# A change to a kernel

A Trainium2 kernel in Tile. Each change is traced through the code before it is run; then its result is given, and at the end why.

## The inputs

From the reference program:

~~~python
D_MODEL = 1024
BATCH = 1
SEQ = 1024
DEPTH = 1
D_MIX = D_MODEL
NSA_HEADS = 8
NSA_KV_GROUPS = 2
NSA_HEAD_DIM = 64
NSA_HPG = NSA_HEADS // NSA_KV_GROUPS
CMP_BLOCK = 32
CMP_STRIDE = 16
CMP_HIDDEN = 256
SLC_BLOCK = 64
SLC_TOPK = 8
WINDOW = 512
FORCE_SCORE = 1e4
GLA_HEADS = 4
GLA_DK = 64
GLA_DV = 128
GLA_GATE_RANK = 16
GLA_TAU = 16.0
GLA_CHUNK = 64
ROPE_THETA = 500000.0
ROT_DIM = NSA_HEAD_DIM // 4
D_FF = 2816
CONV_W = 3
EPS = 1e-6
Q_BLOCK = 64
NEG = -1e30
NSA_Q_W = NSA_HEADS * NSA_HEAD_DIM
NSA_KV_W = NSA_KV_GROUPS * NSA_HEAD_DIM
GLA_QK_W = GLA_HEADS * GLA_DK
GLA_V_W = GLA_HEADS * GLA_DV
IN_SPLITS = [NSA_Q_W, 6 * NSA_KV_W, 3 * NSA_HEADS, GLA_QK_W, GLA_QK_W, GLA_V_W, GLA_GATE_RANK, GLA_V_W]
D_IN = sum(IN_SPLITS)
kernel_name = 'hymba_nsa_gla_convffn_block'
_drawn_inputs = setup_inputs
def setup_inputs(seed: int = 0) -> dict:
    key = jax.random.key(seed)
    ks = jax.random.split(key, 24)
    L = DEPTH
    def nrm(k, shape, scale):
        return jax.random.normal(k, shape, jnp.float32) * scale
    def gain(k, shape):
        return 1.0 + 0.05 * jax.random.normal(k, shape, jnp.float32)
    cmp_in = CMP_BLOCK * NSA_HEAD_DIM
    return {
        'x': nrm(ks[0], (BATCH, SEQ, D_MODEL), 1.0),
        'attn_norm': gain(ks[1], (L, D_MODEL)),
        'w_in': nrm(ks[2], (L, D_MODEL, D_IN), D_MODEL ** -0.5),
        'nsa_q_norm': gain(ks[3], (L, NSA_HEAD_DIM)),
        'nsa_k_norm': gain(ks[4], (L, 3, NSA_HEAD_DIM)),
        'cmp_pos_k': nrm(ks[5], (L, CMP_BLOCK, NSA_HEAD_DIM), 0.1),
        'cmp_pos_v': nrm(ks[6], (L, CMP_BLOCK, NSA_HEAD_DIM), 0.1),
        'cmp_w1_k': nrm(ks[7], (L, cmp_in, CMP_HIDDEN), cmp_in ** -0.5),
        'cmp_w2_k': nrm(ks[8], (L, CMP_HIDDEN, NSA_HEAD_DIM), CMP_HIDDEN ** -0.5),
        'cmp_w1_v': nrm(ks[9], (L, cmp_in, CMP_HIDDEN), cmp_in ** -0.5),
        'cmp_w2_v': nrm(ks[10], (L, CMP_HIDDEN, NSA_HEAD_DIM), CMP_HIDDEN ** -0.5),
        'gla_w_gate2': nrm(ks[11], (L, GLA_GATE_RANK, GLA_QK_W), GLA_GATE_RANK ** -0.5),
        'gla_b_gate': nrm(ks[12], (L, GLA_QK_W), 0.1),
        'gla_out_norm': gain(ks[13], (L, GLA_DV)),
        'w_out': nrm(ks[14], (L, D_MIX, D_MODEL), D_MIX ** -0.5),
        'ffn_norm': gain(ks[15], (L, D_MODEL)),
        'w_up': nrm(ks[16], (L, D_MODEL, 2 * D_FF), D_MODEL ** -0.5),
        'conv_w': nrm(ks[17], (L, CONV_W, 2 * D_FF), CONV_W ** -0.5),
        'conv_b': nrm(ks[18], (L, 2 * D_FF), 0.02),
        'w_down': nrm(ks[19], (L, D_FF, D_MODEL), D_FF ** -0.5),
    }
def setup_inputs(seed=0):
    import zlib
    import numpy as np
    out = dict(_drawn_inputs(seed))
    spreads = {}
    factors = {'nsa_q_norm': 8.0,
     'nsa_k_norm': 8.0,
     'cmp_pos_k': 8.0,
     'cmp_pos_v': 2.749,
     'gla_b_gate': 3.028,
     'conv_b': 4.15,
     'gla_out_norm': 2.921}
    for name, (base, spread) in spreads.items():
        noise = np.random.default_rng([zlib.crc32(name.encode()), seed]).standard_normal(out[name].shape)
        drawn = base * np.exp(spread * noise) if base else spread * noise
        out[name] = __import__('jax').numpy.asarray(drawn.astype(out[name].dtype))
    for name, factor in factors.items():
        out[name] = (out[name] * factor).astype(out[name].dtype)
    return out
~~~

## The kernel

This version passes the check below. Parts that the changes do not touch are left out, as marked.

~~~python
import numpy as np
from contextlib import ExitStack
import concourse.bass as bass
import concourse.tile as tile
from concourse import mybir
F = mybir.dt.float32
R = mybir.dt.float32r
I32 = mybir.dt.int32
AF = mybir.ActivationFunctionType
OP = mybir.AluOpType
X = mybir.AxisListType.X
PSUM = bass.MemoryType.PSUM
DRAM = bass.MemoryType.DRAM
S, D = 1024, 1024
NT, NK = 8, 8
EPS = 1e-6
# ... lines 17 to 23 stand in the diff
def body(tc, I, out, tap=lambda name, ap: None):
    nc = tc.nc
    V, A, P, T, SY = nc.vector, nc.scalar, nc.gpsimd, nc.tensor, nc.sync
    es = ExitStack()
    def pool(stack, name, bufs=1, space=None, side=None):
        kw = {} if space is None else {"space": space}
        if side:
            kw["side"] = side
        if space is not DRAM:
            kw["reuse_waits"] = "tile"
        return stack.enter_context(tc.tile_pool(name=name, bufs=bufs, **kw))
    con = pool(es, "con")
    dr = pool(es, "dr", space=DRAM)
    def const(name, shape, dt=F, eng=None):
        t = con.tile(shape, dt, name=name)
        (eng or SY).dma_start(t, I[name])
        return t
    def hi_of(dst, src, scale=1.0):
        A.activation(dst, src, AF.Copy, scale=scale)
    def lo_of(dst, src, hi, eng=None):
        (eng or V).tensor_sub(dst, src, hi.bitcast(F))
    def rsqrt(pl, dst, src, mul, n):
        a = pl.tile([128, n], F, name="rs_a", tag="rs_a", bufs=3)
        u = pl.tile([128, n], F, name="rs_u", tag="rs_u", bufs=3)
        ti = pl.tile([128, n], I32, name="rs_i", tag="rs_i", bufs=3)
        V.tensor_scalar(a, src, mul, EPS, op0=OP.mult, op1=OP.add)
        V.tensor_scalar(ti, a.bitcast(I32), 1, None, op0=OP.logical_shift_right)
        V.tensor_scalar(dst.bitcast(I32), ti, -1.0, 1597463007.0, op0=OP.mult, op1=OP.add)
        for _ in range(3):
# ... lines 53 to 60 stand in the diff
    q_d = dr.tile([NT, 128, 8, 128], R, name="q_d")
    ls_d = dr.tile([NT, 128, 256], F, name="ls_d")
    def split(dst_h, dst_l, src, eng=None):
        hi_of(dst_h, src)
        lo_of(dst_l, src, dst_h, eng)
    sW = ExitStack()
    wpool = pool(sW, "wpool", 12)
    rawp = pool(sW, "rawp", 4)
    xtp = pool(sW, "xtp", XB)
    def w_load(src, n, eng=None):
        raw = rawp.tile([128, 512], F, name="wraw")
        SY.dma_start(raw[:, :n], src)
        hi = wpool.tile([128, 512], R, name="whi")
        lo = wpool.tile([128, 512], R, name="wlo")
        split(hi[:, :n], lo[:, :n], raw[:, :n], eng or P)
        return hi[:, :n], lo[:, :n]
    def x_load(src):
        xt = []
        for i in range(2):
            xt.append(xtp.tile([128, 2, 4, 128], R, name="xt"))
            P.dma_start(xt[i], src[i])
        return xt
    def zmm(ps, xt, W):
        for k in range(NK):
            wh, wl = W[k]
            x = xt[k // 4][:, :, k % 4]
            T.matmul(ps, x[:, 0], wh, start=(k == 0), stop=False)
            T.matmul(ps, x[:, 0], wl, start=False, stop=False)
            T.matmul(ps, x[:, 1], wh, start=False, stop=(k == NK - 1))
    s1 = ExitStack()
    nsa = pool(s1, "nsa")
    kst = nsa.tile([128, 2, 4, S], R, name="kst")
    Vst = nsa.tile([128, NT, 4, 128], R, name="Vst")
    kcT = nsa.tile([128, 2, 2, 64], R, name="kcT")
    Vc = nsa.tile([64, 2, 128], R, name="Vc")
    gate = nsa.tile([128, NT, 24], F, name="gate")
    rxh = nsa.tile([128, NT], F, name="rxh")
    rx8 = nsa.tile([128, NT], F, name="rx8")
    with ExitStack() as sp:
        cc = pool(sp, "cc")
        def cconst(name, shape, dt=F):
# ... lines 102 to 114 stand in the diff
            for i, z in enumerate(zs):
                sq = c2.tile([128, n, 64], F, name=f"nsq{n}", tag="nsq")
                A.activation(sq, z, AF.Square)
                V.tensor_reduce(ss[:, i * n:(i + 1) * n], sq, axis=X, op=OP.add)
            rr = c2.tile([128, m], F, name=f"nrr{m}", bufs=2)
            rsqrt(c2, rr, ss, 1.0 / 64, m)
            return [rr[:, i * n:(i + 1) * n] for i in range(len(zs))]
        def rope_gain(z, n, rr, gain_b, cs, eng=P):
            V.tensor_tensor(z, z, rr[:, :, None].to_broadcast([128, n, 64]), op=OP.mult)
            eng.tensor_tensor(z, z, gain_b, op=OP.mult)
            cosb = cs[:, 0:1].to_broadcast([128, n, 8])
            sinb = cs[:, 1:2].to_broadcast([128, n, 8])
# ... lines 127 to 132 left out
            eng.tensor_tensor(z[:, :, 8:16], m[:, 2], m[:, 3], op=OP.add)
        def evac(t, zq, qpass):
            n = 8 if qpass else 4
            r = rx[:, t:t + 1]
            z = c2.tile([128, 8, 64], F, name="zqk", bufs=4)[:, :n]
            A.activation(z, zq[:, :n * 64].rearrange("p (h d) -> p h d", d=64), AF.Copy, scale=r)
            if not qpass:
                vv = c2.tile([128, 4, 64], F, name="vv")
                V.tensor_scalar(vv, zq[:, 256:].rearrange("p (h d) -> p h d", d=64), r, None, op0=OP.mult)
                split(Vst[:, t, :, 0:64], Vst[:, t, :, 64:128], vv)
            return z
        def heads(t, z, rr, qpass):
            n = 8 if qpass else 4
            rope_gain(z, n, rr, hgain[:, 0:8] if qpass else hgain[:, 8:12], rope[:, t], V if t % 2 else P)
            comb = c2.tile([128, 8, 2, 64], R, name="comb", bufs=2)
            if qpass:
                split(comb[:, :, 0], comb[:, :, 1], z)
                qst = c2.tile([128, 8, 128], R, name="qst", bufs=2)
# ... lines 151 to 157 stand in the diff
                if i == 0 or qpass:
                    A.activation(dst, trp, AF.Copy)
                else:
                    V.tensor_copy(dst, trp)
            if qpass:
                A.dma_start(q_d[t].bitcast(F), qst.bitcast(F))
        def pair(t, z, qpass, kept=[]):
            kept.append((t, z))
            if len(kept) == 2:
                for (tt, zz), rr in zip(kept, norms([z for _, z in kept], 8 if qpass else 4)):
                    heads(tt, zz, rr, qpass)
                kept.clear()
        with ExitStack() as sx:
# ... lines 171 to 175 left out
            wah = wap.tile([128, NK, NA], R, name="wah")
            wal = wap.tile([128, NK, NA], R, name="wal")
            WA = [(wah[:, k], wal[:, k]) for k in range(NK)]
            xts = {}
            def x_first(t, eng):
                raw = xr_p.tile([128, NK, 128], F, name="xraw")
                SY.dma_start(raw, I["xT"][t])
                sq = xr_p.tile([128, NK, 128], F, name="xsq", bufs=1)
                A.activation(sq, raw, AF.Square)
                eng.tensor_tensor(raw, raw, again[:, :, None].to_broadcast([128, NK, 128]), op=OP.mult)
                xt = []
                for i in range(2):
# ... lines 188 to 211 stand in the diff
                V.tensor_scalar(kcvc[:, t], ps[:, :256], rx[:, t:t + 1], None, op0=OP.mult)
                V.tensor_scalar(gl[:, t], ps[:, 256:NA], rx[:, t:t + 1], None, op0=OP.mult)
                zq = zp.tile([128, 512], F, name="z")
                zmm(zq, xt, WC)
                for i in range(2):
                    A.dma_start(x_d[t, i].bitcast(F), xt[i].bitcast(F))
                pair(t, evac(t, zq, False), False)
            V.tensor_scalar(rxh, rx, 0.5, None, op0=OP.mult)
            V.tensor_scalar(rx8, rx, 0.125, None, op0=OP.mult)
        cp = pool(sp, "cp", 1)
        wg2 = cconst("wg2", [17, 256])
        cgain = cconst("cgain", [128, 64])
        ropec = cconst("ropec", [128, 2, 8])
        pe = cconst("pe", [128, 2, 2, 8])
        w2 = cconst("w2", [128, 2, 2, 64])
        P.tensor_scalar(hgain[:, 0:8], hgain[:, 0:8], -0.125, 1.0, op0=OP.mult, op1=OP.mult)
        def compress(kv):
            w1s = []
            for i in range(4):
                w1s.append(cp.tile([128, 4, 256], F, name="w1", bufs=4))
                SY.dma_start(w1s[i], I["w1"][kv, i])
# ... lines 233 to 239 stand in the diff
                for g in range(2):
                    for par in range(2):
                        V.tensor_copy(T2[par * 64:(par + 1) * 64, :, g, hf * 32:(hf + 1) * 32],
                                      src[g * 64:(g + 1) * 64, :, :, par])
            h1 = pp.tile([128, 512], F, name="h1", bufs=2)
            for half in range(2):
                tb = cp.tile([128, 8, 2, 64], F, name="tb", bufs=2)
                for g in range(2):
                    (P if half else V).tensor_tensor(tb[:, :, g], T2[:, :, g, half:half + 64],
                                                     pe[:, kv, half][:, :, None].to_broadcast([128, 8, 64]), op=OP.add)
                for r in range(8):
                    j = half * 8 + r
# ... lines 252 to 258 stand in the diff
            V.tensor_copy(geT, trp[:, :256].rearrange("p (c n) -> p c n", c=2))
            for c in range(2):
                T.matmul(h1[:, 256:320], geT[:, c], w2[:, kv, c], start=(c == 0), stop=(c == 1),
                         skip_group_check=True)
            cr = cp.tile([128, 1, 64], F, name="cr")
            V.tensor_copy(cr[:, 0], h1[:, 256:320])
            ch = cp.tile([128, 2, 64], R, name="ch")
            cl = cp.tile([128, 2, 64], R, name="cl")
            if kv == 0:
# ... lines 268 to 274 stand in the diff
                split(ch[:, 0], cl[:, 0], cr[:, 0])
                for g in range(2):
# ... lines 277 to 299 stand in the diff
            A.activation(ab, ab, AF.Ln, bias=1.0)
# ... lines 301 to 306 stand in the diff
            xt = x_load(x_d[t])
            zq = zp.tile([128, 512], F, name="z")
            zmm(zq, xt, WC)
            pair(t, evac(t, zq, True), True)
    with ExitStack() as sp:
        ap1 = pool(sp, "ap1", 1)
        ac = pool(sp, "ac")
        def aconst(name, shape, dt=F):
            t = ac.tile(shape, dt, name=name)
            SY.dma_start(t, I[name])
# ... lines 317 to 325 left out
        P.tensor_scalar(ogain, ogain, 0.5, 1.0, op0=OP.mult, op1=OP.mult)
        pg = pool(sp, "pg", 1, PSUM)
        pT = pool(sp, "pT", 2, PSUM)
        pO = pool(sp, "pO", 1, PSUM)
        pS = pool(sp, "pS", 2, PSUM)
        gp = pool(sp, "gp", 1)
        g2 = pool(sp, "g2", 1)
        a2 = pool(sp, "a2", 2)
        def attention(t, groups=(0, 1)):
# ... lines 335 to 337 left out
            if 0 in groups:
                cmask = a2.tile([128, 64], F, name="cmask")
                SY.dma_start(cmask, I["cmask"][t])
                qst = a2.tile([128, 8, 128], R, name="qst")
                P.dma_start(qst, q_d[t])
                kept[t] = cmask, qst
            cmask, qst = kept[t]
            for g in groups:
# ... lines 346 to 348 left out
                def soft(h, n, kcols, mask, Pt, sc):
                    m = 3e38
                    for c in range(0, n, 512):
                        e = min(n, c + 512)
                        ps = pS.tile([128, 512], F, name="S")
                        for i in range(2):
                            T.matmul(ps[:, :e - c], qst[:, h], kcols(i, c, e), start=(i == 0), stop=(i == 1))
                        m2 = a2.tile([128, 1], F, name="m", bufs=8)
                        V.tensor_tensor_reduce(Pt[:, c:e], ps[:, :e - c], mask[:, c:e], 1.0, m, op0=OP.add,
                                               op1=OP.min, accum_out=m2)
                        m = m2
                    A.activation(Pt, Pt, AF.Exp, bias=m, scale=-1.0, accum_out=sc)
                def pv(n, get, Vt):
# ... lines 362 to 387 stand in the diff
                    hs = a2.tile([128, 66], F, name="hs", bufs=1)
                    V.tensor_scalar(hs[:, 1:65], Pc[:, 0], rs[:, 0:1], None, op0=OP.mult)
                    for h in range(1, 4):
                        V.scalar_tensor_tensor(hs[:, 1:65], Pc[:, h], rs[:, h:h + 1], hs[:, 1:65],
                                               op0=OP.mult, op1=OP.add)
                    bs = a2.tile([128, 16], F, name="bs")
                    V.tensor_reduce(bs, hs[:, 1:65].rearrange("p (j i) -> p j i", i=4), axis=X, op=OP.add)
                    V.tensor_tensor(bs[:, 1:16], bs[:, 1:16], hs[:, 4:64:4], op=OP.add)
                    V.tensor_tensor(bs, bs, bforce[:, t - 4], op=OP.max)
                    V.tensor_tensor(bs, bs, bcaus[:, t - 4], op=OP.min)
                    m8 = a2.tile([128, 8], F, name="m8")
                    V.max(m8, bs)
# ... lines 400 to 406 stand in the diff
                    P.tensor_scalar(smask[:, t * 128:nk], wmask[:, 512:640], 1.0, 1.0, op0=OP.mult, op1=OP.mult)
# ... lines 408 to 447 stand in the diff
            W1 = []
            for k in range(4):
                hi, lo = w_load(I["wGo"][p, k], 512)
                for i in range(2):
                    W1.append((hi[:, i * 256:(i + 1) * 256], lo[:, i * 256:(i + 1) * 256]))
            return W0, W1
        def bank(name, tag="gc", bufs=GC):
            return pg.tile([128, 512], F, name=name, tag=tag, bufs=bufs)
        def gla_z(p, t, W0, W1):
            xt = x_load(x_d[t])
            r = rx[:, t:t + 1]
            z0 = bank("z0", "gz", GZ)
            zmm(z0, xt, W0)
            qk = g2.tile([128, 512], F, name="qk", bufs=2)
            A.activation(qk[:, 0:128], z0[:, 0:128], AF.Copy, scale=rx8[:, t:t + 1])
            A.activation(qk[:, 128:], z0[:, 128:], AF.Copy, scale=r)
            z1 = bank("z1", "gz", GZ)
            zmm(z1[:, :256], xt, W1)
            th = g2.tile([128, 256], F, name="th")
            A.activation(th, z1[:, :256], AF.Tanh, scale=rxh[:, t:t + 1])
            gs = g2.tile([128, 256], F, name="gs", bufs=2)
            A.activation(gs, z1[:, :256], AF.Copy, scale=r)
            V.scalar_tensor_tensor(gs, th, 1.0, gs, op0=OP.add, op1=OP.mult)
            P.tensor_tensor(gs, gs, ogain, op=OP.mult)
            return qk, gs
        def gla(p, t, qk, gs):
            b = t % 2
            v = qk[:, 256:512]
            ls = g2.tile([128, 128], F, name="ls", bufs=2)
            SY.dma_start(ls, ls_d[t, :, p * 128:(p + 1) * 128])
            cu = bank("cu")
            T.matmul(cu[:, 0:128], cum[:, 0], ls, start=True, stop=True)
            T.matmul(cu[:, 128:256], cum[:, 1], ls, start=True, stop=True)
            T.matmul(cu[:, 256:258], ls, dsel, start=True, stop=True, skip_group_check=True)
            E = g2.tile([128, 258], F, name="E")
            A.activation(E, cu[:, :258], AF.Exp)
            E2 = g2.tile([128, 128], F, name="E2")
            A.activation(E2, cu[:, :128], AF.Exp, scale=-1.0)
            dec = E[:, 256:258]
            qh = g2.tile([128, 128], F, name="qh")
            kh = g2.tile([128, 128], F, name="kh")
            kt = g2.tile([128, 128], F, name="kt")
            P.tensor_tensor(qh, qk[:, 0:128], E[:, 0:128], op=OP.mult)
            P.tensor_tensor(kh, qk[:, 128:256], E2, op=OP.mult)
            P.tensor_tensor(kt, qk[:, 128:256], E[:, 128:256], op=OP.mult)
            tr = bank("tr")
            T.transpose(tr[:, 0:128], qh, ident)
# ... lines 495 to 505 stand in the diff
            if t:
                P.tensor_scalar(Sm, St[:, p], dec[:, 0:1], 1.0, op0=OP.mult, op1=OP.mult)
                T.matmul(o[:, :256], qT[:, 0], Sm, start=True, stop=False, skip_group_check=True)
            for h in range(2):
                T.matmul(o[:, h * 128:(h + 1) * 128], AT[b][:, h], v[:, h * 128:(h + 1) * 128], start=(t == 0),
                         stop=True, skip_group_check=True)
            if t < NT - 1:
                kv = bank("kv")
                T.matmul(kv[:, :256], kt, v, start=True, stop=True)
                for h in range(2):
                    hs = slice(64 * h, 64 * h + 64)
                    fs = slice(128 * h, 128 * h + 128)
                    V.scalar_tensor_tensor(St[hs, p, fs], St[hs, p, fs], dec[hs, 1:2], kv[hs, fs],
                                           op0=OP.mult, op1=OP.add)
            osq = g2.tile([128, 2, 128], F, name="osq", bufs=1)
            ov = o[:, :256].rearrange("p (h c) -> p h c", h=2)
            A.activation(osq, ov, AF.Square)
            ss = g2.tile([128, 2], F, name="ss")
            V.tensor_reduce(ss, osq, axis=X, op=OP.add)
            ro = g2.tile([128, 2], F, name="ro")
            rsqrt(g2, ro, ss, 1.0 / 128, 2)
# ... lines 527 to 530 left out
            tr2 = bank("tr2")
            for h in range(2):
                T.transpose(tr2[:, h * 128:(h + 1) * 128], og[:, h], ident)
            gT = g2.tile([128, 2, 2, 128], R, name="gT")
            split(gT[:, 0], gT[:, 1], tr2[:, :256].rearrange("p (h c) -> p h c", h=2))
            A.dma_start(mix_d[t, 1, :, :, 2 * p:2 * p + 2].bitcast(F), gT.bitcast(F))
        kept = {}
        units = [(t, g) for t in range(NT) for g in range(2)]
# ... lines 539 to 550 left out
                gla_step(gi)
                gi += 1
            with tc.high_priority(1200):
                attention(t, (g,))
            done += c
        while gi < 17:
            gla_step(gi)
# ... lines 558 to 602 stand in the diff
        cb = fc.tile([128, 2 * NJ], F, name="cb")
        SY.dma_start(cw, I["cw"])
        SY.dma_start(cb, I["cb"])
# ... lines 606 to 621 stand in the diff
                us.append(pu.tile([128, S], F, name="u"))
            for hf in range(2):
# ... lines 624 to 632 stand in the diff
                c = 2 * j + b
                A.activation(y, u, AF.Identity, bias=cb[:, c:c + 1], scale=cw[:, c, 2:3])
                V.scalar_tensor_tensor(y[:, 1:], u[:, :S - 1], cw[:, c, 1:2], y[:, 1:], op0=OP.mult, op1=OP.add)
                V.scalar_tensor_tensor(y[:, 2:], u[:, :S - 2], cw[:, c, 0:1], y[:, 2:], op0=OP.mult, op1=OP.add)
                ys.append(y)
            A.activation(ys[0], ys[0], AF.Silu)
            V.tensor_tensor(ys[1], ys[0], ys[1], op=OP.mult)
            ah = ap_.tile([128, S], R, name="ah")
            al = ap_.tile([128, S], R, name="al")
# ... lines 642 to 644 left out
            raw = wp.tile([128, D], F, name="wdraw", bufs=1)
            SY.dma_start(raw, I["wD"][j])
            dh = wp.tile([128, D], R, name="wdhi", bufs=4)
            dl = wp.tile([128, D], R, name="wdlo", bufs=4)
            hi_of(dh, raw)
            lo_of(dl, raw, dh, P)
            dws[j] = (dh, dl)
        def down(js, last):
            for t in range(NT):
                for hf in range(2):
                    sl = slice(hf * 512, hf * 512 + 512)
                    ts = slice(t * 128, t * 128 + 128)
                    p = pd.tile([128, 512], F, name="pd")
                    n = 0
                    for j in js:
                        (a, al), (w, wl) = acts[j], dws[j]
# ... lines 661 to 669 stand in the diff
            for j in js:
                up(j)
            if prev:
                down(prev, False)
            prev = js
        down(prev, True)
    es.close()
_OUTS = [((S, D), "float32")]
def _constants():
    f = np.float32
    C = {"ident": np.eye(128, dtype=f)}
    i = np.arange(128)
    L = np.zeros((2, 128, 128), f)
    sp, s = i[:, None], i[None, :]
    L[0] = ((sp <= s).astype(f) - (sp <= 63)) / 16.0
    L[1] = (sp > s) / 16.0
    C["cum"] = np.ascontiguousarray(L.transpose(1, 0, 2))
    C["dsel"] = np.stack([(i <= 63) / 16.0, np.ones(128) / 16.0], 1).astype(f)
    C["caus_i"] = (sp <= s).astype(np.int32)
    half = 8
    inv = (500000.0 ** (-np.arange(half, dtype=np.float64) / half)).astype(f)
    pos = np.arange(S, dtype=f)
    ang = (pos[:, None] * inv[None, :]).astype(f).astype(np.float64)
    cs = np.stack([np.cos(ang), np.sin(ang)], 1).astype(f)
    C["rope"] = np.ascontiguousarray(cs.reshape(8, 128, 2, 8).transpose(1, 0, 2, 3))
# ... lines 695 to 700 left out
    wm[:, :128] = np.where(s > sp, 0.0, BIG)
    wm[:, 512:] = np.where(s <= sp, 0.0, BIG)
    C["wmask"] = wm
    q = np.arange(S).reshape(8, 128).T
# ... lines 705 to 714 left out
def prep(inputs):
# ... lines 716 to 719 left out
    g = {"q": (0, 512), "kc": (512, 640), "vc": (640, 768), "ks": (768, 896), "vs": (896, 1024),
         "kw": (1024, 1152), "vw": (1152, 1280), "gate": (1280, 1304), "gq": (1304, 1560), "gk": (1560, 1816),
# ... lines 722 to 724 left out
    I = {"x": c(x)}
    I["xT"] = c(x.T.reshape(8, 128, 8, 128).transpose(2, 1, 0, 3))
    I["wA"] = c(cols("kc", "vc", "glr", "gate").reshape(4, 2, 128, NA).transpose(0, 2, 1, 3))
    gq, gk, gv, go = cols("gq"), cols("gk"), cols("gv"), cols("gout")
# ... lines 729 to 736 left out
    hg = np.stack([qg] * 8 + [kg[1]] * 2 + [kg[2]] * 2)
# ... lines 738 to 746 left out
    wu = a["w_up"][0].reshape(8, 128, 2, 22, 128)
# ... lines 748 to 767 left out
~~~

## The check

Each version is built for the chip and then run in the instruction-level simulator with its race detector on. The run must end, and the outputs must be finite and agree with the reference within bounds. A version can fail by a data race, a semaphore race, a deadlock, NaN or inf, wrong values, a read of memory that it has not written, or a refusal by the build. The simulator fills memory that was never written with NaN and refuses most reads of bytes that still belong to an earlier tile. Tile gives a tile its slot at its first write; tiles of one tag take their slots in the order in which the code first writes them, while other ready work may be reordered; a deadlock over slots is found when the kernel is built.

## Change 1, to the kernel above

~~~diff
--- before.py
+++ after.py
@@ -17,7 +17,11 @@
 NA = 296
 NJ = 22
 LEAD = 0.8
+HG = 2
 XB = 3
+HF = 10
+TK = 3
+TC = 1
 GC = 2
 GZ = 1
 BIG = 1e30
@@ -53,8 +57,8 @@
             V.scalar_tensor_tensor(u, dst, -0.5, dst, op0=OP.mult, op1=OP.mult)
             V.tensor_tensor(u, u, a, op=OP.mult)
             V.scalar_tensor_tensor(dst, u, 1.5, dst, op0=OP.add, op1=OP.mult)
-    ident = const("ident", [128, 128])
-    again = const("again", [128, NK])
+    ident = con.tile([128, 128], F, name="ident")
+    again = con.tile([128, NK], F, name="again")
     rx = con.tile([128, NT], F, name="rx")
     mix_d = dr.tile([NT, 2, 128, 2, 4, 128], R, name="mix_d")
     x_d = dr.tile([NT, 2, 128, 2, 4, 128], R, name="x_d")
@@ -102,13 +106,13 @@
             t = cc.tile(shape, dt, name=name)
             SY.dma_start(t, I[name])
             return t
-        zp = pool(sp, "zpC", 3, PSUM)
+        zp = pool(sp, "zpC", 2, PSUM)
         pp = pool(sp, "ppC", 1, PSUM)
         kcvc = cc.tile([128, NT, 256], F, name="kcvc")
         gl = cc.tile([128, NT, 40], F, name="gl")
         c2 = pool(sp, "c2", 1)
-        rope = cconst("rope", [128, NT, 2, 8])
-        hgain = cconst("hgain", [128, 12, 64])
+        rope = cc.tile([128, NT, 2, 8], F, name="rope")
+        hgain = cc.tile([128, 12, 64], F, name="hgain")
         def norms(zs, n):
             m = n * len(zs)
             ss = c2.tile([128, m], F, name=f"nss{m}", bufs=2)
@@ -151,7 +155,7 @@
             else:
                 split(comb[:, 0:4], comb[:, 4:8], z[:, :, None, :].to_broadcast([128, 4, 2, 64]))
             for i in range(2):
-                trp = pp.tile([128, 4, 128], F, name="trk", tag="tr", bufs=3)
+                trp = pp.tile([128, 4, 128], F, name="trk", tag="trk", bufs=TK)
                 for h in range(4):
                     T.transpose(trp[:, h], comb[:, 4 * i + h].bitcast(F).rearrange("p a d -> p (a d)"), ident)
                 dst = qst[:, 4 * i:4 * i + 4] if qpass else kst[:, i, :, t * 128:(t + 1) * 128]
@@ -188,24 +192,31 @@
                     x = (xfp if i else xtp).tile([128, 2, 4, 128], R, name="xt")
                     split(x[:, 0], x[:, 1], raw[:, 4 * i:4 * i + 4], V)
                     xt.append(x)
+                return xt, sq
+            def x_stat(t, sq):
                 st = pp.tile([128, 512], F, name="st", tag="h1", bufs=2)
                 ssq = c2.tile([128, 128], F, name="ssq", tag="vv")
                 V.tensor_reduce(ssq, sq.rearrange("p k t -> p t k"), axis=X, op=OP.add)
                 T.matmul(st[:, 0:1], ssq, ones, start=True, stop=True)
                 rsqrt(c2, rx[:, t:t + 1], st[:, 0:1], 1.0 / D, 1)
-                return xt
             for k2 in range(4):
                 raw = wap.tile([128, 2, NA], F, name="araw", bufs=2)
                 SY.dma_start(raw, I["wA"][k2])
                 ks = slice(2 * k2, 2 * k2 + 2)
                 if k2 == 0:
-                    xts[0] = x_first(0, V)
-                split(wah[:, ks], wal[:, ks], raw, V)
+                    SY.dma_start(again, I["again"])
+                    xts[0], sq = x_first(0, V)
+                split(wah[:, ks], wal[:, ks], raw, P if k2 % 2 else V)
+            x_stat(0, sq)
             WC = [w_load(I["wC"][1, k], 512, V if k % 2 else P) for k in range(NK)]
-            xts[1] = x_first(1, P)
+            for dst, name in ((ident, "ident"), (rope, "rope"), (hgain, "hgain")):
+                SY.dma_start(dst, I[name])
+            xts[1], sq = x_first(1, P)
+            x_stat(1, sq)
             for t in range(NT):
                 if t + 2 < NT:
-                    xts[t + 2] = x_first(t + 2, P)
+                    xts[t + 2], sq = x_first(t + 2, P)
+                    x_stat(t + 2, sq)
                 xt = xts.pop(t)
                 ps = zp.tile([128, 512], F, name="z")
                 zmm(ps[:, :NA], xt, WA)
@@ -233,7 +244,7 @@
             T2 = cp.tile([128, 8, 2, 65], F, name="T2")
             V.memset(T2[:, :, :, 64:65], 0.0)
             for hf in range(2):
-                trp = pp.tile([128, 512], F, name="tr", bufs=3)
+                trp = pp.tile([128, 512], F, name="tr", bufs=TC)
                 for i in range(4):
                     T.transpose(trp[:, i * 128:(i + 1) * 128], kcvc[:, hf * 4 + i, kv * 128:(kv + 1) * 128], ident)
                 src = trp.rearrange("p (q r a) -> p r q a", r=8, a=2)
@@ -252,7 +263,7 @@
                     T.matmul(h1[:, :256], tb[:, r], w1s[j // 4][:, j % 4], start=(j == 0), stop=(j == 15))
             ge = cp.tile([128, 256], F, name="ge")
             A.activation(ge, h1[:, :256], AF.Gelu_apprx_tanh)
-            trp = pp.tile([128, 512], F, name="tr", bufs=3)
+            trp = pp.tile([128, 512], F, name="tr", bufs=TC)
             geT = cp.tile([128, 2, 128], F, name="geT", tag="ab")
             for c in range(2):
                 T.transpose(trp[:, c * 128:(c + 1) * 128], ge[:, c * 128:(c + 1) * 128], ident)
@@ -268,7 +279,7 @@
                 rope_gain(cr, 1, norms([cr], 1)[0], cgain[:, None, :], ropec)
                 split(ch, cl, cr.to_broadcast([128, 2, 64]))
                 for i, src in ((0, ch), (1, cl)):
-                    trp = pp.tile([128, 512], F, name="tr", bufs=3)
+                    trp = pp.tile([128, 512], F, name="tr", bufs=TC)
                     T.transpose(trp[:, :128], src.bitcast(F).rearrange("p a d -> p (a d)"), ident)
                     V.tensor_copy(kcT[:, i], trp[:, :128].rearrange("p (g n) -> p g n", g=2))
             else:
@@ -277,23 +288,21 @@
                     A.activation(Vc[:, g, 0:64], ch[g * 64:(g + 1) * 64, 0].bitcast(F), AF.Copy)
                     A.activation(Vc[:, g, 64:128], cl[g * 64:(g + 1) * 64, 0].bitcast(F), AF.Copy)
         WC = [w_load(I["wC"][0, k], 512) for k in range(NK)]
-        for kv in range(2):
-            compress(kv)
-        glT = [cc.tile([17, 128], F, name=f"glT{i}") for i in range(2)]
-        for i in range(2):
-            V.memset(glT[i], 1.0)
+        compress(0)
+        glT = cp.tile([17, 4, 128], F, name="glT")
+        V.memset(glT, 1.0)
         A.activation(gate, gl[:, :, 16:40], AF.Exp, scale=-1.0)
         for t4 in range(2):
             ab = cp.tile([128, 2, 512], F, name="ab")
             ls = cp.tile([128, 2, 512], F, name="ls")
+            tg = pp.tile([128, 4, 128], F, name="tg", tag="tr", bufs=TC)
+            for i in range(4):
+                T.transpose(tg[:16, i], gl[:, 4 * t4 + i, 0:16], ident)
+            V.tensor_copy(glT[0:16], tg[:16])
             for t2 in range(2):
                 sm = pp.tile([128, 512], F, name="sm", tag="h1", bufs=2)
                 for i in range(2):
-                    t = 4 * t4 + 2 * t2 + i
-                    tg = pp.tile([128, 512], F, name="tg", tag="tr", bufs=3)
-                    T.transpose(tg[:16, :128], gl[:, t, 0:16], ident)
-                    V.tensor_copy(glT[i][0:16], tg[:16, :128])
-                    T.matmul(sm[:, i * 256:(i + 1) * 256], glT[i], wg2, start=True, stop=True)
+                    T.matmul(sm[:, i * 256:(i + 1) * 256], glT[:, 2 * t2 + i], wg2, start=True, stop=True)
                 A.activation(ab[:, t2], sm, AF.Abs)
                 V.tensor_scalar(ls[:, t2], sm, 0.0, None, op0=OP.min)
             A.activation(ab, ab, AF.Exp, scale=-1.0)
@@ -301,6 +310,7 @@
             P.tensor_tensor(ls, ls, ab, op=OP.subtract)
             for t in range(4):
                 A.dma_start(ls_d[4 * t4 + t], ls[:, t // 2, t % 2 * 256:t % 2 * 256 + 256])
+        compress(1)
         V.tensor_scalar(gate, gate, 1.0, None, op0=OP.add)
         V.reciprocal(gate, gate)
         for t in range(NT):
@@ -362,26 +372,25 @@
                     tp = pT.tile([128, 4, 128], F, name="pt")
                     for h in range(4):
                         T.transpose(tp[:n, h], get(h), ident)
-                    ph = a2.tile([128, 512], R, name="PTh")
-                    pl = a2.tile([128, 512], R, name="PTl")
+                    ph = ap1.tile([128, 512], R, name="PTh", bufs=2)
+                    pl = ap1.tile([128, 512], R, name="PTl", bufs=2)
                     src = tp.rearrange("p h q -> p (h q)")[:n]
                     hi_of(ph[:n], src)
                     lo_of(pl[:n], src, ph[:n])
                     for y in (ph, pl):
                         T.matmul(O, Vt, y[:n], start=(nmm[0] == 0), stop=(nmm[0] == total - 1))
                         nmm[0] += 1
-                def scales(sums, br):
-                    rs = a2.tile([128, 4], F, name=f"rs{br}")
-                    V.reciprocal(rs, sums)
-                    sc = a2.tile([128, 4], F, name=f"sc{br}")
-                    gv = gate[:, t].rearrange("p (h b) -> p h b", b=3)[:, g * 4:g * 4 + 4, br]
-                    V.tensor_tensor(sc, rs, gv, op=OP.mult)
-                    return rs, sc
+                def scales(rs, sc, sums, br, a, e):
+                    V.reciprocal(rs[:, a:e], sums[:, a:e])
+                    gv = gate[:, t].rearrange("p (h b) -> p h b", b=3)[:, g * 4 + a:g * 4 + e, br]
+                    V.tensor_tensor(sc[:, a:e], rs[:, a:e], gv, op=OP.mult)
                 sums = a2.tile([128, 4], F, name="sum0")
                 Pc = a2.tile([128, 4, 64], F, name="Pc")
                 for h in range(4):
                     soft(g * 4 + h, 64, lambda i, c, e: kcT[:, i, g, c:e], cmask, Pc[:, h], sums[:, h:h + 1])
-                rs, sc = scales(sums, 0)
+                rs = a2.tile([128, 4], F, name="rs0")
+                sc = a2.tile([128, 4], F, name="sc0")
+                scales(rs, sc, sums, 0, 0, 4)
                 if t == 0:
                     V.tensor_scalar(sc, sc, rvalid, None, op0=OP.mult)
                 if t >= 4:
@@ -400,7 +409,7 @@
                     V.match_replace(bs, m8, bs, -3.0 * BIG)
                     bm = a2.tile([128, 16], F, name="bm")
                     V.tensor_scalar(bm, bs, -2.0 * BIG, BIG, op0=OP.is_gt, op1=OP.mult)
-                    smask = a2.tile([128, 1024], F, name="smask", bufs=1)
+                    smask = ap1.tile([128, 1024], F, name="smask", bufs=1)
                     P.tensor_scalar(smask[:, :t * 128].rearrange("p (j i) -> p j i", i=64),
                                     bm[:, :2 * t, None].to_broadcast([128, 2 * t, 64]), 1.0, 1.0,
                                     op0=OP.mult, op1=OP.mult)
@@ -408,40 +417,41 @@
                     ms = smask[:, :nk]
                 else:
                     ms = wmask[:, 640 - nk:]
-                for h in range(4):
-                    P.tensor_scalar(Pc[:, h], Pc[:, h], sc[:, h:h + 1], 1.0, op0=OP.mult, op1=OP.mult)
+                P.tensor_tensor(Pc, Pc, sc[:, :, None].to_broadcast([128, 4, 64]), op=OP.mult)
                 pv(64, lambda h: Pc[:, h], Vc[:, g])
                 for br, n, mask, kbase in ((2, nw, wmask[:, 640 - nw:], k0), (1, nk, ms, 0)):
                     bi = (0 if br == 1 else 2) + g
                     sums = a2.tile([128, 4], F, name=f"sum{br}")
+                    rs = a2.tile([128, 4], F, name=f"rs{br}")
+                    sc = a2.tile([128, 4], F, name=f"sc{br}")
                     Ps = []
                     for h in range(4):
                         Pt = ap1.tile([128, 1024 if br == 1 else 640], F, name=f"P{br}", bufs=5 if br==1 else 4)
                         Ps.append(Pt)
                         soft(g * 4 + h, n, lambda i, c, e: kst[:, i, bi, kbase * 128 + c:kbase * 128 + e],
                              mask, Pt[:, :n], sums[:, h:h + 1])
-                    rs, sc = scales(sums, br)
-                    for h in range(4):
-                        P.tensor_scalar(Ps[h][:, :n], Ps[h][:, :n], sc[:, h:h + 1], 1.0, op0=OP.mult, op1=OP.mult)
+                        if h % HG == HG - 1:
+                            scales(rs, sc, sums, br, h + 1 - HG, h + 1)
+                            for hh in range(h + 1 - HG, h + 1):
+                                P.tensor_scalar(Ps[hh][:, :n], Ps[hh][:, :n], sc[:, hh:hh + 1], 1.0,
+                                                op0=OP.mult, op1=OP.mult)
                     for kt in range(n // 128):
                         pv(128, lambda h: Ps[h][:, kt * 128:(kt + 1) * 128], Vst[:, kbase + kt, bi])
-                oh = a2.tile([64, 4, 128], F, name="oh", bufs=1)
+                oh = ap1.tile([64, 4, 128], F, name="oh", bufs=1)
                 A.activation(oh, O[64:128].rearrange("p (h q) -> p h q", h=4), AF.Copy)
-                mx = a2.tile([128, 2, 128], F, name="mx", bufs=1)
+                mx = ap1.tile([128, 2, 128], F, name="mx", bufs=1)
                 Ov = O.rearrange("p (c a q) -> p c a q", c=2, a=2)
                 ov = oh.rearrange("p (c a) q -> p c a q", a=2)
                 for a in range(2):
                     V.tensor_tensor(mx[64 * a:64 * a + 64], Ov[0:64, :, a], ov[:, :, a], op=OP.add)
-                ms_ = a2.tile([128, 2, 2, 128], R, name="ms_", bufs=1)
+                ms_ = ap1.tile([128, 2, 2, 128], R, name="ms_", bufs=1)
                 split(ms_[:, 0], ms_[:, 1], mx, P)
                 A.dma_start(mix_d[t, 0, :, :, 2 * g:2 * g + 2].bitcast(F), ms_.bitcast(F))
         St = gp.tile([128, 2, 256], F, name="St")
         Sm = gp.tile([128, 256], F, name="Sm")
-        qbd = [gp.tile([128, 2, 128], F, name=f"qbd{i}") for i in range(2)]
         AT = [gp.tile([128, 2, 128], F, name=f"AT{i}") for i in range(2)]
         P.memset(St, 0.0)
         for i in range(2):
-            P.memset(qbd[i], 0.0)
             P.memset(AT[i], 0.0)
         def gla_w(p):
             W0 = [w_load(I["wG"][p, k], 512) for k in range(NK)]
@@ -495,11 +505,10 @@
             T.transpose(tr[:, 128:256], kh, ident)
             qT = g2.tile([128, 2, 128], F, name="qT")
             A.activation(qT.rearrange("p a q -> p (a q)"), tr[:, 0:256], AF.Copy)
+            at = bank("at")
             for h in range(2):
                 hs = slice(64 * h, 64 * h + 64)
-                V.tensor_copy(qbd[b][hs, h], tr[hs, 0:128])
-            at = bank("at")
-            T.matmul(at[:, :256], qT[:, 1], qbd[b], start=True, stop=True)
+                T.matmul(at[:, h * 128:(h + 1) * 128], qT[hs, 1], qT[hs, 0], start=True, stop=True)
             V.copy_predicated(AT[b], caus[:, None, :].to_broadcast([128, 2, 128]),
                               at[:, :256].rearrange("p (h q) -> p h q", h=2))
             o = bank("o")
@@ -558,45 +567,62 @@
             gi += 1
     s1.close()
     late = pool(es, "late", side="right")
-    h = late.tile([128, NT, D], F, name="h")
-    hnh = [late.tile([128, NK, 512], R, name=f"hnh{i}") for i in range(2)]
-    hnl = [late.tile([128, NK, 512], R, name=f"hnl{i}") for i in range(2)]
     fgain = late.tile([128, NK], F, name="fgain")
+    hsq = late.tile([128, 768], F, name="hsq")
+    order = [(t, hf) for t in range(NT) for hf in range(2)]
+    h = {o: late.tile([128, 512], F, name="h%d%d" % o) for o in order[10:]}
+    late2 = pool(es, "late2", side="right")
+    for o in order[:10]:
+        h[o] = late2.tile([128, 512], F, name="h%d%d" % o)
+    late3 = pool(es, "late3", side="right")
+    hn_ = [[late3.tile([128, 8, 512], R, name=f"hn{i}{c}") for c in range(2)] for i in range(2)]
+    wu = pool(es, "wu", 2, side="right")
     SY.dma_start(fgain, I["fgain"])
     with ExitStack() as sp:
         mp = pool(sp, "mp", 2)
-        zp = pool(sp, "zpO", 4, PSUM)
+        zp = pool(sp, "zpO", 2, PSUM)
         pp = pool(sp, "ppO", 2, PSUM)
-        for hf in range(2):
-            WO = [w_load(I["wO"][hf, k], 512, V if k % 2 else P) for k in range(NK)]
-            cs = slice(hf * 512, hf * 512 + 512)
+        for half in (1, 0):
+            WO = [[w_load(I["wO"][hf, 4 * half + k], 512, V if k % 2 and not half else P) for k in range(4)]
+                  for hf in range(2)]
             for t in range(NT):
-                xt = x_load(mix_d[t])
-                xr = mp.tile([128, 512], F, name="xres")
-                SY.dma_start(xr, I["x"][t * 128:(t + 1) * 128, cs])
-                ps = zp.tile([128, 512], F, name="zo")
-                zmm(ps, xt, WO)
-                V.tensor_tensor(h[:, t, cs], ps, xr, op=OP.add)
-                if hf:
-                    sq = mp.tile([128, D], F, name="hsq", bufs=1)
-                    ss = mp.tile([128, 1], F, name="hss")
-                    A.activation(sq, h[:, t], AF.Square, accum_out=ss)
-                    rr = mp.tile([128, 1], F, name="hrr")
-                    rsqrt(mp, rr, ss, 1.0 / D, 1)
-                    hn = mp.tile([128, D], F, name="hn")
-                    V.tensor_scalar(hn, h[:, t], rr, None, op0=OP.mult)
-                    for c in range(2):
-                        tp = pp.tile([128, 4, 128], F, name="hT")
-                        for i in range(4):
-                            k = 4 * c + i
-                            T.transpose(tp[:, i], hn[:, k * 128:(k + 1) * 128], ident)
-                        hg = mp.tile([128, 4, 128], F, name="hg")
-                        V.tensor_tensor(hg, tp, fgain[:, 4 * c:4 * c + 4, None].to_broadcast([128, 4, 128]),
-                                        op=OP.mult)
-                        dst = (slice(None), slice(4 * c, 4 * c + 4), slice(t % 4 * 128, (t % 4 + 1) * 128))
-                        split(hnh[t // 4][dst], hnl[t // 4][dst], hg, P)
+                xt = xtp.tile([128, 2, 4, 128], R, name="xt")
+                P.dma_start(xt, mix_d[t, half])
+                for hf in range(2):
+                    ps = zp.tile([128, 512], F, name="zo")
+                    for k in range(4):
+                        wh, wl = WO[hf][k]
+                        T.matmul(ps, xt[:, 0, k], wh, start=(k == 0), stop=False)
+                        T.matmul(ps, xt[:, 0, k], wl, start=False, stop=False)
+                        T.matmul(ps, xt[:, 1, k], wh, start=False, stop=(k == 3))
+                    ht = h[t, hf]
+                    if half:
+                        xr = rawp.tile([128, 512], F, name="wraw")
+                        SY.dma_start(xr, I["x"][t * 128:(t + 1) * 128, hf * 512:hf * 512 + 512])
+                        A.activation(ht, ps, AF.Copy)
+                        P.tensor_tensor(ht, ht, xr, op=OP.add)
+                    else:
+                        V.tensor_tensor(ht, ps, ht, op=OP.add)
+                if half:
+                    continue
+                ss = mp.tile([128, 2], F, name="hss")
+                for hf in range(2):
+                    A.activation(hsq[:, :512], h[t, hf], AF.Square, accum_out=ss[:, hf:hf + 1])
+                s1_ = mp.tile([128, 1], F, name="hs1")
+                V.tensor_tensor(s1_, ss[:, 0:1], ss[:, 1:2], op=OP.add)
+                rr = mp.tile([128, 1], F, name="hrr")
+                rsqrt(mp, rr, s1_, 1.0 / D, 1)
+                for c in range(2):
+                    hn = mp.tile([128, 512], F, name="hn")
+                    V.tensor_scalar(hn, h[t, c], rr, None, op0=OP.mult)
+                    tp = pp.tile([128, 4, 128], F, name="hT")
+                    for i in range(4):
+                        T.transpose(tp[:, i], hn[:, i * 128:(i + 1) * 128], ident)
+                    hg = mp.tile([128, 4, 128], F, name="hg")
+                    V.tensor_tensor(hg, tp, fgain[:, 4 * c:4 * c + 4, None].to_broadcast([128, 4, 128]), op=OP.mult)
+                    ts = slice(t % 4 * 128, (t % 4 + 1) * 128)
+                    split(hn_[t // 4][c][:, 0:4, ts], hn_[t // 4][c][:, 4:8, ts], hg, V if c else P)
     sW.close()
-    tap("h", h)
     with ExitStack() as sp:
         fc = pool(sp, "fc")
         cw = fc.tile([128, 2 * NJ, 3], F, name="cw")
@@ -606,16 +632,16 @@
         wp = pool(sp, "wpF", 2)
         ap_ = pool(sp, "actF", 4)
         tp = pool(sp, "tmpF", 1)
-        pu = pool(sp, "pu", 2, PSUM)
+        pu = pool(sp, "pu", 2, PSUM, "right")
         pd = pool(sp, "pd", 4, PSUM)
         acts, dws = {}, {}
         def up(j):
             ys, us, ws = [], [], []
             for b in range(2):
-                raw = wp.tile([128, 8, 128], F, name="wuraw")
+                raw = wu.tile([128, 8, 128], F, name="wuraw")
                 SY.dma_start(raw, I["wU"][j, b])
-                whi = wp.tile([128, 8, 128], R, name="wuhi")
-                wlo = wp.tile([128, 8, 128], R, name="wulo")
+                whi = wu.tile([128, 8, 128], R, name="wuhi")
+                wlo = wu.tile([128, 8, 128], R, name="wulo")
                 hi_of(whi, raw)
                 lo_of(wlo, raw, whi, P)
                 ws.append((whi, wlo))
@@ -624,9 +650,10 @@
                 sl = slice(hf * 512, hf * 512 + 512)
                 for (whi, wlo), u in zip(ws, us):
                     for k in range(NK):
-                        T.matmul(u[:, sl], whi[:, k], hnh[hf][:, k], start=(k == 0), stop=False)
-                        T.matmul(u[:, sl], whi[:, k], hnl[hf][:, k], start=False, stop=False)
-                        T.matmul(u[:, sl], wlo[:, k], hnh[hf][:, k], start=False, stop=(k == NK - 1))
+                        x = hn_[hf][k // 4]
+                        T.matmul(u[:, sl], whi[:, k], x[:, k % 4], start=(k == 0), stop=False)
+                        T.matmul(u[:, sl], whi[:, k], x[:, 4 + k % 4], start=False, stop=False)
+                        T.matmul(u[:, sl], wlo[:, k], x[:, k % 4], start=False, stop=(k == NK - 1))
             for b in range(2):
                 u = us[b]
                 y = tp.tile([128, S], F, name=f"y{b}")
@@ -661,9 +688,9 @@
                         for l, r in ((a, w), (a, wl), (al, w)):
                             T.matmul(p, l[:, ts], r[:, sl], start=(n == 0), stop=(n == 3 * len(js) - 1))
                             n += 1
-                    V.tensor_tensor(h[:, t, sl], h[:, t, sl], p, op=OP.add)
-                if last:
-                    A.dma_start(out[t * 128:(t + 1) * 128], h[:, t])
+                    V.tensor_tensor(h[t, hf], h[t, hf], p, op=OP.add)
+                    if last:
+                        (SY if hf else A).dma_start(out[t * 128:(t + 1) * 128, sl], h[t, hf])
         groups = [list(range(a, min(a + 2, NJ))) for a in range(0, NJ, 2)]
         prev = None
         for js in groups:
~~~

### Trace

1. Hunks in order.
- Constants: `HG=2`, `TK=3`, `TC=1`, `HF=10`.
- `ident`, `again`, `rope`, `hgain`: allocated without a DMA, loaded later.
- `zpC` goes from 3 to 2 bufs. `trk` gets its own tag with 3 bufs. Tag `tr` drops to 1 buf.
- `x_first` splits off `x_stat` (tags `h1`, `vv`, `xsq`). The `wah/wal` split alternates between V and P.
- `glT` becomes one `[17,4,128]` tile. `tg` becomes `[128,4,128]`. `compress(1)` moves after the `t4` loop.
- Attention: `PTh`, `PTl`, `smask`, `oh`, `mx`, `ms_` move to `ap1`. `scales` works on a head range. `Pc` is scaled by one `tensor_tensor`.
- GLA: `qbd` is removed. Two matmuls with 64-partition operands write `at`.
- Out-projection: `h` becomes 16 tiles, with `hn_`, `hsq`, `wu`, a loop over `half`, and `zpO` at 2 bufs.
- FFN: `pu` goes on the right side, the up-weights come from `wu`, `hn_` is indexed anew, and the output is stored per half.

2. Are the constants written before their first read? `SY.dma_start(again, ...)` precedes `x_first(0, V)`, the first reader. `ident`, `rope` and `hgain` are loaded after `WC`. Their first readers are in `heads`, reached by `pair` at t=1, which is later in the code. The `hgain[:, 0:8]` scaling is later still. All four are covered.

3. Does PSUM fit in the first phase? `z` 2 banks, `trk` 3 (4×128×4 = 2048 B each), `tr` 1, `h1` 2: total 8 of 8. The old total was 3+3+2 = 8. Per trip t, `ps` and `zq` take the two `z` slots. `ps` is released by the two `tensor_scalar` reads and `zq` by `evac`, and neither needs a later `z` tile. No slot cycle forms.

4. Can `xsq` with `bufs=1` block? `x_first(0)` writes `sq`, and `x_stat(0, sq)` reads it after the k2 loop. The next `xsq` write is `x_first(1)`, after `x_stat(0)` in the code. The reduce needs only `sq` and a `vv` slot. For t=0..5, `x_stat(t+2)` follows its `x_first` directly. `rx[:, t]` is written before trip t reads it.

5. Tag `tr` with one slot. In `compress`, each `trp` is read by copies into `T2`, `geT` or `kcT` before the next is written, and none of those copies depends on a later `trp`. `geT` shares tag `ab`. The order is now `geT`(kv=0), `ab`(t4=0), `ab`(t4=1), `geT`(kv=1), each finished before the next. `glT` row 16 holds 1.0 from the memset. Rows 0:16 of all four slices are rewritten per `t4`. `glT[:, 2*t2+i]` gives token tile `4*t4+2*t2+i`, which matches the store `ls[:, t//2, t%2*256:...]`. The four transposes into `tg[:16, i]` do not accumulate, and they all take full 128-partition inputs.

6. Attention scaling. At h=1, `scales(..., 0, 2)` reads `sums[:, 0:2]`, written by `soft` for h=0,1. At h=3 it reads `sums[:, 2:4]`. The gate slice `g*4+a:g*4+e` has the same width as `rs[:, a:e]`. `P.tensor_tensor(Pc, Pc, sc...)` has SBUF operands only, and the same broadcast form runs on P in `rope_gain` with `cosb`. The `hs` reads of `Pc` precede it in the code, and Tile tracks that write-after-read. Buffer counts of the moved tiles are unchanged.

7. The new `at` matmuls. `qT` is `[128,2,128]`: slice 0 is `qh` transposed, slice 1 is `kh` transposed, and partitions carry the key dimension.
- h=0: `lhsT=qT[0:64,1]`, `rhs=qT[0:64,0]`, output `at[:, 0:128]`.
- h=1: `lhsT=qT[64:128,1]`, `rhs=qT[64:128,0]`, output `at[:, 128:256]`.

The values equal the old block-diagonal product. Both start flags are harmless, because each matmul overwrites its own columns and nothing accumulates later.

8. Which row tile and which bank does each of them use? The Trainium skill, TensorE: Matmul & The Clock Gate, says the row position follows the start partition of `lhsT`/`rhs`, and that K<128 matmuls in distinct row groups run concurrently. So h=0 sits at row 0 and h=1 at row 64. `at = bank("at")` is one `[128,512]` fp32 tile, which is one 2 KiB bank. Columns 0:256 are bytes 0 to 1023 of it. Both outputs span M=128 partitions, all four quadrants. The old code issued one K=128 matmul here.

9. Does anything order the two? They are adjacent on TensorE and write disjoint columns. Both depend on the same `A.activation(qT...)` and the same slot, so both are ready at once and no data dependency links them. Tile gives two TensorE instructions queue order only. The Trainium skill, PSUM — Partial Sum Buffer, says different row tiles may not access one bank at the same time and that software must synchronise them. It reports a collision error measured at four or more fp32 columns. Here there are 128 columns, and no printed line puts a wait between them. The conflict arises at the first `gla` call and at every later call.

10. Out-projection slots. `WO` holds 8 `whi` and 8 `wlo` tiles per half against 12 slots. The loads for half=0 take four free slots, then wait for the half=1 matmuls. Those need the `xt` and `zo` slots. The `xr` tiles of half=1 come before the half=0 `wraw` tiles in the code, so tag order matches dependency order. `xt` from `mix_d[t, half]` pairs with `wO[hf, 4*half+k]`, as `xt[k//4]` did in `zmm`. `ht` is first written by the ScalarE copy at half=1. P then adds `xr` in SBUF. At half=0, V reads one PSUM input.

11. `hn_` indices. The write puts hi in `[:, 0:4, ts]` and lo in `[:, 4:8, ts]` of `hn_[t//4][c]`, for k=4c+i. `up` reads `hn_[hf][k//4]` at `k%4` and `4+k%4`. For t=0..7 all four `ts` ranges of both halves are filled. `hsq[:, :512]` is only a sink. The stores cover 8×2 blocks of `out`.

12. Space. The right side grows from about 96 KiB to 123 KiB per partition: `h` 32, `hn_` 64, `hsq` 3, `wu` 24. During the out-projection, `wpool` 48, `rawp` 8, `xtp` 12 and `mp` about 8 are added. That is about 199 KiB before `con`, below roughly 208. In the FFN, `wu` replaces the same 24 KiB in `wp`. PSUM there is `pu` 2×2 banks plus `pd` 4, total 8. How the allocator reuses the freed `nsa` space depends on lines and behaviour not printed.

13. Weighing. The first phase and the attention changes close on printed lines. The one fault found is the pair of `at` matmuls from row tiles 0 and 64 writing one bank with only queue order between them, present on every schedule. A refusal for SBUF space at build would come earlier but is only possible, since the estimate stays under the limit. The forecast is a PSUM bank conflict at the first `gla` call.

Verdict before the run: it fails with a data race (chance of passing: 17 in 100).

### Result

The version failed with a data race.

~~~text
PsumBankConflict: PSUM bank conflict (core 0): PE WRITE(at_2791) and the earlier PE WRITE(at_2791) both use PSUM bank 1, partitions 0-31, and nothing orders them: the earlier instruction is PE instruction #1265 and engine PE is only synchronized with PE instructions through #1252. PSUM collision: two Tensor Engine matmuls from different row tiles (stationary operands at SBUF partitions 0 and 64, tiling mode 64x128) write the same PSUM bank quadrant (partitions 0-127 and 0-127) without ordering. The PE array runs different row tiles of one tiling mode concurrently; on trn2 this is NRT error 1004 (PSUM_COLLISION) at 4 or more fp32 columns per matmul and silently wrong sums at 1-2 columns.
Prior Instruction I-2792 :  PE Matmult out=[dt.float32@at_2791_set:[[512, 128], [1, 128]]] in=[dt.float32@qT_2789_set:[[256, 64], [1, 128]], dt.float32@qT_2789_set+128:[[256, 64], [1, 128]]] start_tensor_calc=True stop_tensor_calc=True tile_size=(64, 128) tile_position=(0, 0) 
Current Instruction I-2793 :  PE Matmult out=[dt.float32@at_2791_set+128:[[512, 128], [1, 128]]] in=[dt.float32@qT_2789_set+16384:[[256, 64], [1, 128]], dt.float32@qT_2789_set+16512:[[256, 64], [1, 128]]] start_tensor_calc=True stop_tensor_calc=True tile_size=(64, 128) tile_position=(64, 0)  update:S[PE_49]+=2
~~~

## Trying a fix

Steps 8 and 9 found this fault. `at_2791` is the tile of `at = bank("at")`, and I-2792 and I-2793 are its h=0 and h=1 matmuls, unordered in bank 1. A bank per row tile supplies the separation and keeps `qbd` removed; other printed matmuls start at partition 0.

~~~diff
--- before.py
+++ after.py
@@ -506,10 +506,9 @@
             qT = g2.tile([128, 2, 128], F, name="qT")
             A.activation(qT.rearrange("p a q -> p (a q)"), tr[:, 0:256], AF.Copy)
-            at = bank("at")
             for h in range(2):
                 hs = slice(64 * h, 64 * h + 64)
-                T.matmul(at[:, h * 128:(h + 1) * 128], qT[hs, 1], qT[hs, 0], start=True, stop=True)
-            V.copy_predicated(AT[b], caus[:, None, :].to_broadcast([128, 2, 128]),
-                              at[:, :256].rearrange("p (h q) -> p h q", h=2))
+                at = bank("at")
+                T.matmul(at[:, :128], qT[hs, 1], qT[hs, 0], start=True, stop=True)
+                V.copy_predicated(AT[b][:, h], caus, at[:, :128])
             o = bank("o")
             if t:
~~~

Two live `at` tiles cannot share a bank, and a reused slot waits for the `copy_predicated` that read the earlier tile. Tag `gc` keeps `GC` = 2, so PSUM stays at 8 banks. The slots come free through reads of `cu` and `tr` that need no later bank, so no deadlock should arise. The likely two-dimensional `caus` fits the half-width copy. The remaining risk is a fault after the first `gla` call, such as in the rewritten out-projection, which the first run never reached. Chance of passing: 85 in 100.

The patched version passed the check.

The run bears out the cause: with one bank per row tile the check passes. The patch cures the fault and keeps `qbd` removed, but it was not run on a chip. It gives up the shared bank: the two `at` tiles use two turns of the `gc` slots where the failing version used one, and one predicated copy becomes two. Both products read `qT`, so they wait for the copy out of `tr` in either version. The printed `caus[:, None, :]` supports the forecast's guess of a two-dimensional `caus`. No other place needs mending.

## Why change 1 failed

The deciding rule stands in the message and in the Trainium skill, PSUM — Partial Sum Buffer: matmuls from different row tiles of one tiling mode must not write one bank quadrant unsynchronised, and queue order does not separate them. Before the change, one matmul over all 128 partitions against the block-diagonal `qbd` wrote `at`, so there was a single writer. A chip would be harmed too, with error 1004 at this width (not run on a chip).

The trace in hindsight. Steps 8 and 9 decided it, and both hold. One detail of step 6 is inexact: `cosb` repeats a middle dimension, while `sc[:, :, None]` repeats the last one, as `again[:, :, None]` does on P in `x_first`; the patched version keeps that line and passes, so the conclusion stands. The bank totals recount to 8 in steps 3 and 12, and the SBUF sums to 123 and 199 KiB. Step 12 was an estimate that left out `con` and the allocator's reuse; the failing run reached the simulator, so the build had accepted the space and found no slot cycle. That settles the doubt and the slot reasoning of steps 3 to 5 and 10. "At the first `gla` call" is likely, since the message does not name the call, and it rested on the left-out `gla_step`. The patched version also ran the out-projection and FFN hunks to the end with outputs within bounds, as steps 10 and 11 argued.

To carry over. When one 128-partition matmul is split into matmuls whose operands start at different partitions, such as 0 and 64, check whether their outputs share a PSUM bank and quadrant. Disjoint columns and TensorE queue order do not keep different row tiles of one tiling mode apart; a separate bank for each does.
